# Schedule and placement tuning of an encoder kernel: engine choice for the w_out split, router softmax, SBUF and PSUM pool order, top-k pacing and activation-table preload around the expert phase

A Trainium2 kernel in Tile, reviewed for correctness before it was run.

## The reference

~~~python
import jax, jax.numpy as jnp
from jax import lax
import numpy as np
D_MODEL = 1024
BATCH = 1
SEQ = 512
DEPTH = 1
DEC_BATCH = 1
DEC_SEQ = 1024
PAST_LEN = 128
CONV_W = D_MODEL // 2
POOL_W = D_MODEL // 2
N_POOL_GROUPS = 4
POOL_GC = POOL_W // N_POOL_GROUPS
POOL_WINDOWS = (2, 4, 8, 16)
KERNEL_SIZE = 31
IN_COLS = 2 * CONV_W + POOL_W
N_EXPERTS = 16
CAPACITY_FACTOR = 2
D_EXPERT = 2 * D_MODEL
PLE_DIM = 256
EPS = 1e-6
kernel_name = "hybrid_conv_pool_ec_encoder"
def rmsnorm(x, g):
    xf = x.astype(jnp.float32)
    y = xf * lax.rsqrt(jnp.mean(xf * xf, axis=-1, keepdims=True) + EPS)
    return (y * g.astype(jnp.float32)).astype(x.dtype)
def layernorm(x, g, b):
    xf = x.astype(jnp.float32)
    mu = jnp.mean(xf, axis=-1, keepdims=True)
    var = jnp.mean(jnp.square(xf - mu), axis=-1, keepdims=True)
    y = (xf - mu) * lax.rsqrt(var + EPS)
    return (y * g.astype(jnp.float32) + b.astype(jnp.float32)).astype(x.dtype)
def conv_module(za, zg, conv_k, conv_b, ln_g, ln_b):
    u = za * jax.nn.sigmoid(zg)
    pad = KERNEL_SIZE // 2
    u = lax.conv_general_dilated(u, conv_k.astype(u.dtype), window_strides=(1,),
                                 padding=[(pad, pad)],
                                 dimension_numbers=("NWC", "WIO", "NWC"),
                                 feature_group_count=CONV_W)
    u = u + conv_b
    u = layernorm(u, ln_g, ln_b)
    return jax.nn.silu(u)
def centred_mean_minus_self(u, w):
    L = u.shape[1]
    uf = u.astype(jnp.float32)
    c = jnp.cumsum(uf, axis=1)
    c = jnp.concatenate([jnp.zeros_like(c[:, :1]), c], axis=1)
    t = jnp.arange(L)
    lo = jnp.maximum(t - w // 2, 0)
    hi = jnp.minimum(t + w // 2 - 1, L - 1)
    s = jnp.take(c, hi + 1, axis=1) - jnp.take(c, lo, axis=1)
    cnt = (hi - lo + 1).astype(jnp.float32)[None, :, None]
    return (s / cnt - uf).astype(u.dtype)
def pool_module(zp, pool_w, pool_scale):
    B, L, _ = zp.shape
    zg = zp.reshape(B, L, N_POOL_GROUPS, POOL_GC)
    pooled = jnp.stack([centred_mean_minus_self(zg[:, :, g], POOL_WINDOWS[g])
                        for g in range(N_POOL_GROUPS)], axis=2)
    y = jnp.einsum("blgc,gcd->blgd", pooled, pool_w) * pool_scale
    return y.reshape(B, L, POOL_W)
def expert_choice_moe(h, w_router, w_gate, w_up, w_down):
    B, L, D = h.shape
    n_tok = B * L
    t = h.reshape(n_tok, D)
    probs = jax.nn.softmax((t @ w_router).astype(jnp.float32), axis=-1)
    cap = CAPACITY_FACTOR * n_tok // N_EXPERTS
    gates, idx = lax.top_k(probs.T, cap)
    xe = jnp.take(t, idx, axis=0)
    a = jnp.einsum("ecd,edf->ecf", xe, w_gate)
    b = jnp.einsum("ecd,edf->ecf", xe, w_up)
    ye = jnp.einsum("ecf,efd->ecd", jax.nn.silu(a) * b, w_down)
    ye = ye * gates[..., None].astype(ye.dtype)
    out = jnp.zeros_like(t).at[idx.reshape(-1)].add(ye.reshape(-1, D))
    return out.reshape(B, L, D)
def run_trunk(x, p, norm1_g, w_in, conv_k, conv_b, conv_ln_g, conv_ln_b, pool_w, pool_scale,
              w_out, norm2_g, w_router, w_gate, w_up, w_down, w_ple, w_pg, b_pg, final_g):
    for i in range(DEPTH):
        h = rmsnorm(x, norm1_g[i])
        z = h @ w_in[i]
        za = z[..., :CONV_W]
        zg = z[..., CONV_W:2 * CONV_W]
        zp = z[..., 2 * CONV_W:]
        yc = conv_module(za, zg, conv_k[i], conv_b[i], conv_ln_g[i], conv_ln_b[i])
        yp = pool_module(zp, pool_w[i], pool_scale[i])
        x = x + jnp.concatenate([yc, yp], axis=-1) @ w_out[i]
        x = x + expert_choice_moe(rmsnorm(x, norm2_g[i]), w_router[i], w_gate[i], w_up[i], w_down[i])
        gate = jax.nn.sigmoid(x @ w_pg[i] + b_pg[i])
        x = x + gate * (p[i] @ w_ple[i])
    return rmsnorm(x, final_g)
def setup_inputs(seed: int = 0) -> dict:
    key = jax.random.key(seed)
    ks = jax.random.split(key, 24)
    f = jnp.float32
    nrm = lambda k, shape, scale: jax.random.normal(k, shape, f) * scale
    return {
        "x_prompt": nrm(ks[0], (BATCH, SEQ, D_MODEL), 1.0),
        "x_sample": nrm(ks[1], (DEC_BATCH, DEC_SEQ, D_MODEL), 1.0),
        "p_prompt": nrm(ks[2], (DEPTH, BATCH, SEQ, PLE_DIM), 1.0),
        "p_sample": nrm(ks[3], (DEPTH, DEC_BATCH, DEC_SEQ, PLE_DIM), 1.0),
        "norm1_g": 1.0 + nrm(ks[4], (DEPTH, D_MODEL), 0.02),
        "w_in": nrm(ks[5], (DEPTH, D_MODEL, IN_COLS), D_MODEL ** -0.5),
        "conv_k": nrm(ks[6], (DEPTH, KERNEL_SIZE, 1, CONV_W), KERNEL_SIZE ** -0.5),
        "conv_b": nrm(ks[7], (DEPTH, CONV_W), 0.02),
        "conv_ln_g": 1.0 + nrm(ks[8], (DEPTH, CONV_W), 0.02),
        "conv_ln_b": nrm(ks[9], (DEPTH, CONV_W), 0.02),
        "pool_w": nrm(ks[10], (DEPTH, N_POOL_GROUPS, POOL_GC, POOL_GC), POOL_GC ** -0.5),
        "pool_scale": 1.0 + nrm(ks[11], (DEPTH, N_POOL_GROUPS, POOL_GC), 0.1),
        "w_out": nrm(ks[12], (DEPTH, D_MODEL, D_MODEL), D_MODEL ** -0.5),
        "norm2_g": 1.0 + nrm(ks[13], (DEPTH, D_MODEL), 0.02),
        "w_router": nrm(ks[14], (DEPTH, D_MODEL, N_EXPERTS), D_MODEL ** -0.5),
        "w_gate": nrm(ks[15], (DEPTH, N_EXPERTS, D_MODEL, D_EXPERT), D_MODEL ** -0.5),
        "w_up": nrm(ks[16], (DEPTH, N_EXPERTS, D_MODEL, D_EXPERT), D_MODEL ** -0.5),
        "w_down": nrm(ks[17], (DEPTH, N_EXPERTS, D_EXPERT, D_MODEL), D_EXPERT ** -0.5),
        "w_ple": nrm(ks[18], (DEPTH, PLE_DIM, D_MODEL), PLE_DIM ** -0.5),
        "w_pg": nrm(ks[19], (DEPTH, D_MODEL, D_MODEL), D_MODEL ** -0.5),
        "b_pg": nrm(ks[20], (DEPTH, D_MODEL), 0.02),
        "final_g": 1.0 + nrm(ks[21], (D_MODEL,), 0.02),
    }
def reference(x_prompt, x_sample, p_prompt, p_sample, norm1_g, w_in, conv_k, conv_b, conv_ln_g,
              conv_ln_b, pool_w, pool_scale, w_out, norm2_g, w_router, w_gate, w_up, w_down,
              w_ple, w_pg, b_pg, final_g):
    y_prompt = run_trunk(x_prompt, p_prompt, norm1_g, w_in, conv_k, conv_b, conv_ln_g, conv_ln_b,
                         pool_w, pool_scale, w_out, norm2_g, w_router, w_gate, w_up, w_down,
                         w_ple, w_pg, b_pg, final_g)
    y_sample = run_trunk(x_sample, p_sample, norm1_g, w_in, conv_k, conv_b, conv_ln_g, conv_ln_b,
                         pool_w, pool_scale, w_out, norm2_g, w_router, w_gate, w_up, w_down,
                         w_ple, w_pg, b_pg, final_g)
    return (y_prompt, y_sample)
_drawn_inputs = setup_inputs
def setup_inputs(seed=0):
    import zlib
    import numpy as np
    out = dict(_drawn_inputs(seed))
    spreads = {}
    factors = {'norm1_g': 3.583,
     'conv_b': 3.83,
     'conv_ln_g': 5.438,
     'conv_ln_b': 6.709,
     'norm2_g': 4.704,
     'b_pg': 200.0,
     'final_g': 20.769}
    for name, (base, spread) in spreads.items():
        noise = np.random.default_rng([zlib.crc32(name.encode()), seed]).standard_normal(out[name].shape)
        drawn = base * np.exp(spread * noise) if base else spread * noise
        out[name] = __import__('jax').numpy.asarray(drawn.astype(out[name].dtype))
    for name, factor in factors.items():
        out[name] = (out[name] * factor).astype(out[name].dtype)
    return out
~~~

## The kernel before

This version passed the check below.

Parts that the change does not touch are left out, as marked.

~~~python
from contextlib import ExitStack
import concourse.bass as bass
from concourse import mybir
from concourse._compat import with_exitstack
F32 = mybir.dt.float32
F32R = mybir.dt.float32r
BF16 = mybir.dt.bfloat16
I32 = mybir.dt.int32
U32 = mybir.dt.uint32
AF = mybir.ActivationFunctionType
OP = mybir.AluOpType
AX = mybir.AxisListType
PSUM = bass.MemoryType.PSUM
SBUF = bass.MemoryType.SB
P = 128
D = 1024
KD = D // P
LP, LS = 512, 1024
T = LP + LS
CW = 512
KS = 31
NE = 16
FE = 2048
KF = FE // P
CP, CS = 64, 128
PLE = 256
EPS = 1e-6
NQ4 = 4
KP = 4 * NQ4
@with_exitstack
def encoder(ctx: ExitStack, tc, xp, xs_, pp, ps_, norm1_g, w_in, conv_k, conv_b, ln_g, ln_b, pool_w,
            pool_scale, w_out, norm2_g, w_router, w_gate, w_up, w_down, w_ple, w_pg, b_pg, final_g,
            yp, ys):
    nc = tc.nc
    ctx.enter_context(tc.manual_schedule())
    yT_d = tc.dram_tile([KD, P, T], F32, name="yT_d")
    acc_d = {"s": tc.dram_tile([LS, D], F32, name="acc_s"), "p": tc.dram_tile([LP, D], F32, name="acc_p")}
# ... lines 38 to 48 left out
    lft, rgt = ExitStack(), ExitStack()
    ctx.enter_context(lft)
    ctx.enter_context(rgt)
    def lpool(name, bufs, st=None):
        return (st or lft).enter_context(tc.tile_pool(name=name, bufs=bufs, side="left"))
    def rpool(name, bufs, st=None):
        return (st or rgt).enter_context(tc.tile_pool(name=name, bufs=bufs, side="right"))
    const = rpool("const", 1)
    small = rpool("small", 4)
    ident = const.tile([P, P], F32, name="ident")
    anti_s = const.tile([P, P], F32, name="anti_s")
    anti_p = const.tile([P, P], F32, name="anti_p")
    icnt = const.tile([P, 2, 4, 8], F32, name="icnt")
    nc.gpsimd.memset(icnt, 1.0)
    for g in range(4):
        h = 1 << g
        for i in range(h):
            nc.gpsimd.memset(icnt[:, 0, g, i:i + 1], 1.0 / (i + h))
        for i in range(h - 1):
            nc.gpsimd.memset(icnt[:, 1, g, i:i + 1], 1.0 / (2 * h - 1 - i))
    vT = const.tile([P, 32], F32, name="vT")
    kT = const.tile([P, 4, 32], F32, name="kT")
    g1T, g2T, cbT = vT[:, 0:8], vT[:, 8:16], vT[:, 16:20]
    lgT, lbT, psT = vT[:, 20:24], vT[:, 24:28], vT[:, 28:32]
    wr = const.tile([P, KD, NE], F32, name="wr")
    sel = const.tile([P, NE], F32, name="sel")
    idx_s = const.tile([P, NE], I32, name="idx_s")
    idx_p = const.tile([P, NE], I32, name="idx_p")
    idx_pp = const.tile([P, NE // 2], I32, name="idx_pp")
    gt_s = const.tile([P, NE], F32, name="gt_s")
    gt_p = const.tile([P, NE], F32, name="gt_p")
# ... lines 80 to 83 left out
    BLK = [LP, LP + 512, 0]
    OUT0 = [LP, LP + 496, 0]
    OUTN = [496, 528, 512]
    ROW = [LP + i * P for i in range(8)] + [i * P for i in range(4)]
    LN = [(0, 2), (2, 1), (3, 2), (5, 2), (7, 1), (8, 2), (10, 2)]
    ps_stack = ExitStack()
    ctx.enter_context(ps_stack)
    ps_z = ps_stack.enter_context(tc.tile_pool(name="psZ", bufs=5, space=PSUM))
    ps_ab = ExitStack()
    ctx.enter_context(ps_ab)
    ps_a = ps_ab.enter_context(tc.tile_pool(name="psA", bufs=1, space=PSUM))
    ps_m = ps_ab.enter_context(tc.tile_pool(name="psM", bufs=1, space=PSUM))
    wbig = lpool("wbig", 8)
    xTp = lpool("xT", 2)
    lf2 = ExitStack()
    ctx.enter_context(lf2)
    stg = lpool("stg", 4, lf2)
    lnp = lpool("ln", 1, lf2)
    ra = ExitStack()
    ctx.enter_context(ra)
    up = rpool("u", 2, ra)
    gp = rpool("gp", 2, ra)
# ... lines 106 to 108 left out
    jp = a1.tile([P, P], I32, name="jp")
    nc.gpsimd.iota(jp, pattern=[[1, P]], base=0, channel_multiplier=-1)
    nc.vector.tensor_scalar(ident, jp, 0.0, None, op0=OP.is_equal)
    def newton(v, y, n, eng):
        t = small.tile([P, 4], F32, name="nw_t")[:, :n]
        for _ in range(3):
            if n == 1 and eng is nc.vector:
                eng.scalar_tensor_tensor(t, y, v, y, op0=OP.mult, op1=OP.mult)
            else:
                eng.tensor_mul(t, y, y)
                eng.tensor_mul(t, t, v)
            eng.tensor_scalar(t, t, -0.5, 1.5, op0=OP.mult, op1=OP.add)
            eng.tensor_mul(y, y, t)
    def seed(v, n):
        si = small.tile([P, 4], F32, name="nw_i")[:, :n]
        y = small.tile([P, 4], F32, name="nw_y")[:, :n]
        nc.vector.tensor_scalar(si.bitcast(I32), v.bitcast(I32), 1, None, op0=OP.logical_shift_right)
        nc.vector.tensor_scalar(y.bitcast(I32), si.bitcast(I32), -1.0, float(0x5F3759DF), op0=OP.mult, op1=OP.add)
        return y
    XR, SSQ, RS = {}, {}, {}
    def x_load(t):
        if t in (2, 3):
            if t == 2:
                XR["23"] = gp.tile([P, 2, D], F32, name="u4", bufs=1)
            XR[t] = XR["23"][:, t - 2, :]
        else:
            XR[t] = stg.tile([P, D], F32, name="st")
        nc.sync.dma_start(XR[t], xrow(ROW[t], P))
    def x_sq(t, w):
        if t % w == 0:
            SSQ["x"] = small.tile([P, 4], F32, name="xsq")
        junk = a1.tile([P, D], BF16, name="junk")
        nc.scalar.activation(junk, XR[t], AF.Square, accum_out=SSQ["x"][:, t % w:t % w + 1])
    def x_rs(t, w, eng=nc.vector):
        v = SSQ.pop("x")[:, :w]
        nc.vector.tensor_scalar(v, v, 1.0 / D, EPS, op0=OP.mult, op1=OP.add)
        y = seed(v, w)
        newton(v, y, w, eng)
        for i in range(w):
            RS[t + i] = y[:, i:i + 1]
    def x_scale(t):
        if t < 4:
            nc.vector.tensor_scalar(XR[t], XR[t], RS.pop(t), None, op0=OP.mult)
        else:
            nc.scalar.activation(XR[t], XR[t], AF.Copy, scale=RS.pop(t))
    xTh, xTl = {}, {}
    def x_T(t, between=None):
        x = XR.pop(t)
        h, i = divmod(t, 2)
        if i == 0:
            xTh[h] = xTp.tile([P, KD, 256], F32R, name="xTh")
            xTl[h] = xTp.tile([P, KD, 256], F32R, name="xTl")
        for q in range(2):
            pt = ps_z.tile([P, 4, P], F32, name="pz")
# ... lines 163 to 170 left out
    WI, WRAW = {}, {}
    def wi_load(n):
        c, j = divmod(n, 3)
        if n % 4 < 2:
            WRAW[n] = lnp.tile([P, KD, P], F32, name=("lb", "sq")[n % 4])
        else:
            WRAW[n] = stg.tile([P, KD, P], F32, name="st")
        f = (4 + c, c, 8 + c)[j]
        nc.sync.dma_start(WRAW[n], w_in[0, :, f * P:(f + 1) * P].rearrange("(k p) n -> p k n", p=P))
    def wi_mul(n):
        nc.vector.tensor_mul(WRAW[n], WRAW[n], g1T[:, :, None].to_broadcast([P, KD, P]))
    def wi_hi(n):
        c, j = divmod(n, 3)
        if c not in WI:
            WI[c] = (wbig.tile([P, KD, 3 * P], F32R, name="wb"), wbig.tile([P, KD, 3 * P], F32R, name="wb"))
# ... lines 186 to 191 left out
    vraw = a1.tile([32, P], F32, name="vraw")
# ... lines 193 to 200 left out
    vraw2 = a1.tile([24, P], F32, name="vraw2")
    kraw = a1.tile([KS, CW], F32, name="pl")
# ... lines 203 to 206 left out
    pw = gp.tile([P, 544], F32, name="ws")[:, :512].rearrange("p (g d) -> p g d", g=4)
    nc.sync.dma_start(pw, pool_w[0].rearrange("g c d -> c g d"))
    nc.sync.dma_start(wr, w_router[0].rearrange("(k p) e -> p k e", p=P))
    pv = ps_m.tile([P, 512], F32, name="pm")
    nc.tensor.transpose(pv[:, 0:8], vraw[:8, :], ident[:8, :8])
    nc.vector.tensor_copy(g1T, pv[:, 0:8])
    def params():
        pv = ps_m.tile([P, 512], F32, name="pm")
# ... lines 215 to 242 left out
    diag = a1.tile([P, 4, 4, NQ4, 32], F32, name="diag")
    pwh = a1.tile([P, 4, P], F32R, name="pwh")
    pwl = a1.tile([P, 4, P], F32R, name="pwl")
    KS4 = {}
    def kshift():
        pk = ps_m.tile([P, 512], F32, name="pm")
# ... lines 249 to 253 left out
        t = KS4["t"] = yo.tile([P, 528], F32, name="yc")
# ... lines 255 to 263 left out
    def consts3():
        jq = a1.tile([P, P], I32, name="jp")
        nc.gpsimd.iota(jq, pattern=[[1, P]], base=0, channel_multiplier=1)
        jr = a1.tile([P, P], F32, name="vraw")
        nc.vector.tensor_scalar(anti_s, jq, 127.0, None, op0=OP.is_equal)
# ... lines 269 to 272 left out
        for k in range(KD):
            nc.vector.tensor_scalar(wr[:, k, :], wr[:, k, :], g2T[:, k:k + 1], None, op0=OP.mult)
    uhalo = a1.tile([P, 4, 31], F32, name="uhalo")
    zhalo = a1.tile([P, 4, 24], F32, name="zhalo")
    UOFF = [15, 31, 15]
    ZOFF = [8, 24, 8]
    U, Z, PZ = {}, {}, {}
    def z_mm(b, c, h, mid, job, it):
        hh = 2 * b + h
        pz = ps_z.tile([P, 2, 256], F32, name="pz")
        wh, wl = WI[c]
        for j in (0, 1, 2):
# ... lines 285 to 288 left out
            if j == 2:
                pq = ps_z.tile([P, 2, 256], F32, name="pz")
# ... lines 291 to 299 left out
    def z_out(b, c, h):
        if h == 0:
            U[b, c] = up.tile([P, 560], F32, name="u")
            Z[b, c] = zpp.tile([P, 544], F32, name="z")
# ... lines 304 to 313 left out
        sg = gp.tile([P, 256], F32, name="sg")
        nc.scalar.activation(sg, pz[:, 0, :], AF.Sigmoid)
        nc.vector.tensor_mul(U[b, c][:, UOFF[b] + h * 256:UOFF[b] + (h + 1) * 256], pz[:, 1, :], sg)
        nc.scalar.activation(Z[b, c][:, ZOFF[b] + h * 256:ZOFF[b] + (h + 1) * 256], pq[:, 0, :], AF.Copy)
# ... lines 318 to 324 left out
    CUT_V = (KP, KP + 7, KP + 11, KS)
# ... lines 326 to 328 left out
    def u_shift(b, c):
        w = min(OUTN[b], 512) + KP - 4
        U4[b, c] = gp.tile([P, 4, 524], F32, name="u4", bufs=1)
# ... lines 332 to 334 left out
    def taps_pe(b, c):
        u = U4.pop((b, c))
        m = min(OUTN[b], 512)
        pt = PT[b, c] = ps_z.tile([P, 512], F32, name="pz")
# ... lines 339 to 342 left out
    def taps_out(b, c):
        m = min(OUTN[b], 512)
        pt = PT[b, c]
        yc = PT[b, c] = yo.tile([P, 528], F32, name="yc")
        nc.scalar.activation(yc[:, :m], pt[:, :m], AF.Identity, bias=cbT[:, c:c + 1])
    def taps(b, c, part):
        n = OUTN[b]
        u, acc = U[b, c], ACC[b, c]
        for s in range(CUT_V[part], CUT_V[part + 1]):
            if s == KP:
                nc.vector.tensor_scalar(acc[:, :n], u[:, s:s + n], kT[:, c, s:s + 1], None, op0=OP.mult)
            else:
                nc.vector.scalar_tensor_tensor(acc[:, :n], u[:, s:s + n], kT[:, c, s:s + 1], acc[:, :n],
                                               op0=OP.mult, op1=OP.add)
        if part == 1 and n > 512:
            for s in range(KP):
                nc.vector.scalar_tensor_tensor(acc[:, 512:n], u[:, s + 512:s + n], kT[:, c, s:s + 1], acc[:, 512:n],
                                               op0=OP.mult, op1=OP.add)
    def conv0(b, c):
        n = OUTN[b]
# ... lines 363 to 366 left out
        for j in range(c + 1):
            m -= 1 << j
            s2 = gp.tile([P, 544], F32, name="ws")
            nc.gpsimd.tensor_add(s2[:, :m], s[:, 0:m], s[:, (1 << j):(1 << j) + m])
            s = s2
        ACC[b, c] = ps_a.tile([P, 1024], F32, name="acc")
        taps(b, c, 0)
        o = 8 - hf
        pl = a1.tile([P, 528], F32, name="pl")
        nc.vector.scalar_tensor_tensor(pl[:, :n], s[:, o:o + n], 1.0 / w, z[:, 8:8 + n],
                                       op0=OP.mult, op1=OP.subtract)
        if b != 1:
            e = small.tile([P, 8], F32, name="edge")
            nc.vector.tensor_mul(e[:, :hf], s[:, o:o + hf], icnt[:, 0, c, :hf])
            nc.vector.tensor_sub(pl[:, :hf], e[:, :hf], z[:, 8:8 + hf])
        if b != 0 and hf > 1:
            e = small.tile([P, 8], F32, name="edge")
# ... lines 384 to 387 left out
    def conv1(b, c):
        n = OUTN[b]
        pl = PL[b, c]
        plh = a1.tile([P, 528], F32R, name="plh")
        pll = a1.tile([P, 528], F32R, name="pll")
# ... lines 393 to 399 left out
    def conv_out(b, c):
# ... lines 401 to 405 left out
        if n > m:
            nc.vector.tensor_scalar(yc[:, m:n], acc[:, m:n], cbT[:, c:c + 1], None, op0=OP.add)
        nc.gpsimd.dma_start(yT_d[c, :, OUT0[b]:OUT0[b] + n], yc[:, :n])
    def pool_mm(b, c, room=None):
        plh, pll = PL.pop((b, c))
        yq = gp.tile([P, 544], F32, name="ws")
        n = OUTN[b]
        pm = ps_m.tile([P, 512], F32, name="pm")
# ... lines 414 to 420 left out
    def ln_steps(q):
        t0, nt = LN[q]
        r0, n = ROW[t0], nt * P
        lb = lnp.tile([P, 4, 256], F32, name="lb")
# ... lines 425 to 427 left out
        xn = lnp.tile([P, 1024], F32, name="sq")
        st = small.tile([P, 2, 8], F32, name="ln_st")
        for t in range(nt):
            px = ps_z.tile([P, 512], F32, name="pz")
# ... lines 432 to 438 left out
        v = small.tile([P, 2], F32, name="ln_v")[:, :nt]
        nc.vector.tensor_scalar(v, st[:, :nt, 1], EPS, None, op0=OP.add)
        r = seed(v, nt)
        newton(v, r, nt, nc.gpsimd)
        nb = small.tile([P, 2], F32, name="ln_nb")[:, :nt]
        nc.gpsimd.tensor_mul(nb, st[:, :nt, 0], r)
        nc.gpsimd.tensor_scalar(nb, nb, -1.0, 0.0, op0=OP.mult, op1=OP.add)
        yield
        for t in range(nt):
# ... lines 448 to 450 left out
        po = [ps_z.tile([P, 2, 256], F32, name="pz") for _ in range(2)]
# ... lines 452 to 456 left out
        for c in range(4):
            x = po[c // 2][:, c % 2, :n]
            nc.scalar.activation(sg[:, c, :n], x, AF.Sigmoid, scale=lgT[:, c:c + 1], bias=lbT[:, c:c + 1])
            nc.scalar.activation(lb[:, c, :n], x, AF.Identity, scale=lgT[:, c:c + 1], bias=lbT[:, c:c + 1])
            if c == 1:
                yield
        nc.vector.tensor_mul(lb[:, :, :n], lb[:, :, :n], sg[:, :, :n])
        nc.gpsimd.dma_start(src, lb[:, :, :n])
        yield
    YR = {}
    def y_load(h):
        r0 = ROW[2 * h]
        YR[h] = [stg.tile([P, 4, 256], F32, name="st") for _ in range(2)]
        for j, t in enumerate(YR[h]):
            nc.sync.dma_start(t, yT_d[4 * j:4 * j + 4, :, r0:r0 + 256].rearrange("k p t -> p k t"))
    def y_prep(h):
        xTh[6 + h] = xTp.tile([P, KD, 256], F32R, name="xTh")
        xTl[6 + h] = xTp.tile([P, KD, 256], F32R, name="xTl")
        for j, t in enumerate(YR.pop(h)):
            a, l = xTh[6 + h][:, 4 * j:4 * j + 4, :], xTl[6 + h][:, 4 * j:4 * j + 4, :]
            nc.scalar.activation(a, t, AF.Copy)
            nc.vector.tensor_sub(l, t, a.bitcast(F32))
    WO, WOR = {}, {}
    def wo_load(k):
        WOR[k] = stg.tile([P, D], F32, name="st")
        nc.sync.dma_start(WOR[k], w_out[0, k * P:(k + 1) * P, :])
    def wo_split(k):
        if k % 3 == 0:
            WO[k // 3] = (wbig.tile([P, 3, D], F32R, name="wb"), wbig.tile([P, 3, D], F32R, name="wb"))
        h, l = WO[k // 3][0][:, k % 3, :], WO[k // 3][1][:, k % 3, :]
        r = WOR.pop(k)
        nc.scalar.activation(h, r, AF.Copy)
        nc.vector.tensor_sub(l, r, h.bitcast(F32))
    LATER = (4, 5, 6, 7, 10, 11)
    X, O, HT, LG, PR, RR = {}, {}, {}, {}, {}, {}
    rows = []
    def row(j):
        return rows[j // 3][:, j % 3, :]
    def h2_row(i):
        return row(4 + i % 2)
    def w_load(i):
        X[i] = row(i % 4)
        nc.sync.dma_start(X[i], xrow(ROW[i], P))
    def w_mm(i, n, part):
        h, tt = divmod(i, 2)
        yh, yl = xTh[6 + h], xTl[6 + h]
        if part == 0:
            O[i, n] = ps_z.tile([P, 512], F32, name="pz")
        o = O[i, n]
# ... lines 506 to 515 left out
    def x1_sq(i, c=slice(0, D)):
        if i not in SSQ:
            SSQ[i] = small.tile([P, 2], F32, name="ssq")
# ... lines 519 to 521 left out
    def x1_rs(i):
        v = small.tile([P, 1], F32, name="rr_v")
        q = SSQ.pop(i)
        if i == 11:
            nc.vector.tensor_add(q[:, 0:1], q[:, 0:1], q[:, 1:2])
        nc.vector.tensor_scalar(v, q[:, 0:1], 1.0 / D, EPS, op0=OP.mult, op1=OP.add)
        y = seed(v, 1)
        newton(v, y, 1, nc.vector if i == 11 else nc.gpsimd)
        r = small.tile([P, 1], F32, name="rr")
        nc.gpsimd.tensor_copy(r, y)
        RR[i] = r
    def x1_T(i, n):
        if n == 0:
            HT[i] = htp.tile([P, KD, P], F32, name="x1T")
        pt = ps_t.tile([P, 4, P], F32, name="pt")
# ... lines 537 to 544 left out
    def route(i):
        ht = HT.pop(i)
        if not LG:
            LG["t"] = ps_s.tile([P, 512], F32, name="sm")
            nc.vector.memset(LG["t"][:, P:3 * P], 0.0)
        lp = LG["t"][:, P * (1 + i % 2):P * (2 + i % 2)]
        for kk in range(2):
            for j in range(4):
                k = 4 * kk + j
                nc.tensor.matmul(lp[32 * j:32 * j + NE, :], wr[:, k, :], ht[:, k, :], start=(kk == 0), stop=(kk == 1),
                                 skip_group_check=True)
        LG[i, "p"] = ht[:, 0, :]
        nc.scalar.activation(LG[i, "p"], lp, AF.Copy)
    def route_sum(i):
        LG[i] = LG["t"][:, i % 4 * NE:(i % 4 + 1) * NE]
        nc.tensor.matmul(LG[i], LG.pop((i, "p")), sel, start=True, stop=True)
    def softmax(i):
        pl, r = LG.pop(i), RR[i]
        nm = small.tile([P, 1], F32, name="nm")
        nc.vector.tensor_reduce(nm, pl, axis=AX.X, op=OP.max, negate=True)
        nc.vector.tensor_mul(nm, nm, r)
        pr = prb[:, i % 2, 32:48] if i in LATER else small.tile([P, NE], F32, name="pr")
        sm = small.tile([P, 1], F32, name="sum")
        nc.scalar.activation(pr, pl, AF.Exp, bias=nm, scale=r, accum_out=sm)
        nc.vector.reciprocal(sm, sm)
        nc.vector.tensor_scalar(pr, pr, sm, None, op0=OP.mult)
        PR[i] = pr
    def probs_T(i):
        pr = PR.pop(i)
        pt = ps_t.tile([P, 512], F32, name="pt")
        o, j = (prS, i % 4) if i < 8 else (prP, i % 2)
        c = slice(j * P, (j + 1) * P)
        if i in LATER:
            nc.tensor.transpose(pt[:48, :P], prb[:, i % 2, :], ident)
            nc.scalar.activation(o[32:48, c], pt[32:48, :P], AF.Copy)
        else:
            nc.tensor.transpose(pt[:NE, :P], pr, ident)
# ... lines 582 to 594 left out
    SA = {}
    def merge_T(key, f):
        pt = ps_t.tile([P, 512], F32, name="pt")
        for v in range(2):
            nc.tensor.transpose(pt[:, v * 48:(v + 1) * 48], f[:, v, :], ident[:48, :48])
        SA[key] = small.tile([P, 2, 48], F32, name="mrg")
        nc.vector.tensor_copy(SA[key], pt[:, :96].rearrange("p (v n) -> p v n", v=2))
    def merge(key, split, anti, gt, ix):
        sa = SA.pop(key)
        pr = ps_t.tile([P, 512], F32, name="pt")
# ... lines 605 to 607 left out
        m = small.tile([P, NE], F32, name="mrm")
        d = small.tile([P, NE], F32, name="mrd")
# ... lines 610 to 615 left out
    XG = {}
    def gather(e, parts="sp"):
        if e >= NE:
            return
        for g, ix in (("s", idx_s[:, e:e + 1]), ("p", idx_pp[:, e // 2:e // 2 + 1])):
            if g in parts and (g == "s" or e % 2 == 0):
                XG[e, g] = xep.tile([P, D], F32, name="xg_" + g)
                nc.gpsimd.indirect_dma_start(out=XG[e, g], out_offset=None, in_=h2_d[g],
                                             in_offset=bass.IndirectOffsetOnAxis(ap=ix, axis=0))
    def pair_idx():
        nc.vector.tensor_copy(idx_pp[:CP, :], idx_p[:CP, 0::2])
        nc.vector.tensor_copy(idx_pp[CP:, :], idx_p[CP:, 1::2])
    XT = {}
    XW = CP + CS + CP
    def own(e):
        return (0, CP, 0) if e % 2 == 0 else (CP, 0, CS)
    def turn(e, q, psum):
        if e >= NE:
            return
        if q == 0:
            if e % 2 == 0:
                XT[e] = (xep.tile([P, KD, 2, XW], F32R, name="xTe"), xep.tile([P, KD, XW], BF16, name="xTb"))
# ... lines 638 to 649 left out
        for j, k in enumerate(ks):
            nc.scalar.activation(xT[:, k, 0, cols], pt[:, j, cols], AF.Copy, scale=g2T[:, k:k + 1])
            nc.vector.scalar_tensor_tensor(xT[:, k, 1, cols], pt[:, j, cols], g2T[:, k:k + 1],
                                           xT[:, k, 0, cols].bitcast(F32), op0=OP.mult, op1=OP.subtract)
        xh, o = xT[:, 2 * q:2 * q + 2, 0, cols].bitcast(F32), xb[:, 2 * q:2 * q + 2, cols]
        if e == 0:
            nc.gpsimd.tensor_copy(o, xh)
        else:
            nc.scalar.activation(o, xh, AF.Copy)
# ... lines 659 to 662 left out
    def turn0(q):
        turn(0, q, lambda: ps_t.tile([P, 512], F32, name="pt").rearrange("p (j c) -> p j c", j=2))
    YL, YP = [20, 22], [23]
    LN_AT = {}
# ... lines 667 to 676 left out
    for it in range(24):
# ... lines 678 to 750 left out
        ln_at(it, "e")
    rawp = hlp = hlp2 = None
    units = []
    for e in range(NE):
# ... lines 755 to 763 left out
    NU = len(units)
    QS = [(u, q) for u in range(NU) for q in range(4)]
    NQ = len(QS)
    RAW, HL = {}, {}
    def load(u, pieces=range(4)):
# ... lines 769 to 771 left out
        if 0 in pieces:
            RAW[u] = rawp.tile([P, KF, 512] if down else [P, KD, D], F32, name="raw")
# ... lines 774 to 778 left out
    def split_hi(qi):
        if qi >= NQ:
            return
        u, q = QS[qi]
        raw = RAW[u]
        if units[u][1] in "gu":
            src = raw[:, :, q * 256:(q + 1) * 256]
            shape = [P, KD, 256]
        elif units[u][1:3] == ("d", NE - 1):
            src = raw[:, 4 * q:4 * q + 4, :]
            shape = [P, 4, 512]
        else:
            src = raw[:, 2 * q:2 * q + 2, :]
            shape = [P, 2, D]
        h = hlp.tile(shape, F32R, name="wh")
        nc.scalar.activation(h, src, AF.Copy)
        HL[qi] = (h, src, shape)
    def split_lo(qi):
# ... lines 797 to 800 left out
        l = hlp2.tile(shape, BF16, name="wl")
# ... lines 802 to 808 left out
    def ple_load():
# ... lines 810 to 812 left out
        WPL["r"] = pep.tile([P, 2, D], F32, name="wp")
        nc.sync.dma_start(WPL["r"], w_ple[0].rearrange("(k p) n -> p k n", p=P))
        WPL["p"] = xep.tile([P, 12, PLE], F32, name="xTe")
        nc.sync.dma_start(WPL["p"][:, 0:4, :], pp[0, 0].rearrange("(t p) c -> p t c", p=P))
        nc.sync.dma_start(WPL["p"][:, 4:12, :], ps_[0, 0].rearrange("(t p) c -> p t c", p=P))
    def ple_split():
        WPL["h"] = pep.tile([P, 2, D], F32R, name="wph")
        WPL["l"] = pep.tile([P, 2, D], F32R, name="wpl")
        nc.scalar.activation(WPL["h"], WPL["r"], AF.Copy)
        nc.gpsimd.tensor_sub(WPL["l"], WPL["r"], WPL["h"].bitcast(F32))
        WPL["o"] = pep.tile([P, 2, D], F32, name="wp")
    def ple_T(i):
        pt = ps_t.tile([P, 4, P], F32, name="pt")
        for k in range(2):
            nc.tensor.transpose(pt[:, k, :], WPL["p"][:, i, k * P:(k + 1) * P], ident)
        ph = pep.tile([P, 2, P], F32R, name="ph", bufs=3)
        pl = pep.tile([P, 2, P], F32R, name="pl", bufs=3)
        nc.scalar.activation(ph, pt[:, 0:2, :], AF.Copy)
        px = WPL["p"][:, i, :].rearrange("p (k t) -> p k t", k=2)
        nc.scalar.activation(px, pt[:, 0:2, :], AF.Copy)
        nc.gpsimd.tensor_sub(pl, px, ph.bitcast(F32))
        PT2[i] = (ph, pl)
    def ple_mm(i, n):
        ph, pl = PT2[i]
        c = slice(n * 512, (n + 1) * 512)
        o = PT2[i, n] = ps_z.tile([P, 512], F32, name="pz")
# ... lines 839 to 851 left out
    AT = {}
    def at(g, f, *a):
        AT.setdefault(g, []).append((f, a))
    rb, rp, lpo = ExitStack(), ExitStack(), ExitStack()
    ctx.enter_context(lpo)
    def open_b():
        nonlocal ps_t, ps_s, htp, tkp, xep, prb, prS, prP
        ra.close()
        ps_ab.close()
        ps_t = ps_ab.enter_context(tc.tile_pool(name="psT", bufs=2, space=PSUM))
        ps_s = ps_ab.enter_context(tc.tile_pool(name="psS", bufs=1, space=PSUM))
        xep = rpool("xe", 1)
        rgt.enter_context(rb)
        htp = rpool("ht", 2, rb)
        tkp = rpool("tk", 1, rb)
        rgt.enter_context(rp)
        prb = tkp.tile([P, 2, 48], F32, name="prb")
        prS = tkp.tile([48, 512], F32, name="prS")
        prP = tkp.tile([48, 256], F32, name="prP")
        nc.gpsimd.memset(prb, 0.0)
        nc.gpsimd.memset(prS, 0.0)
        nc.gpsimd.memset(prP, 0.0)
    LISTS = []
    def list_add(name):
        pr, cap = (prS, CS) if name == "s" else (prP, CP)
        f = tkp.tile([48, 2, P], F32, name="f" + name)
        ind = tkp.tile([48, P], U32, name="i" + name)
        LISTS.append((topk_steps(pr, f, ind, cap), name))
        FL[name] = f
    FL = {}
    credit = [0.0]
    def topk(budget, seg):
        credit[0] = credit[0] + budget if LISTS else 0.0
        while credit[0] > 0 and LISTS:
            g, name = LISTS[0]
            cost = next(g, None)
            if cost is not None:
                credit[0] -= cost
                continue
            LISTS.pop(0)
            if name == "s":
                at(seg + 3, merge_T, "s", FL["s"])
                at(seg + 5, merge, "s", 512, anti_s, gt_s, idx_s)
                at(seg + 5, gather, 0, "s")
            else:
                at(seg + 1, merge_T, "p", FL["p"])
                at(seg + 2, merge, "p", 256, anti_p, gt_p, idx_p)
                at(seg + 2, pair_idx)
                at(seg + 2, gather, 0, "p")
    def weights():
        nonlocal hlp, hlp2, rawp
        lft.close()
        hlp = lpool("hl", 4)
        hlp2 = lpool("hl2", 6)
        rawp = lpool("raw", 2)
        WPL["o2"] = lpool("po", 1, lpo).tile([P, 2, D], F32, name="wo2")
    OB = 14
    for i in range(12):
        a = 4 * i
        at(a + 1, x1_half, i, 0)
        at(a + 3, x1_half, i, 1)
        t = max(a + 2, OB + 2 * i)
        at(t, x1_T, i, 0)
        if i < 11:
            at(a + 3, x1_sq, i)
            at(max(a + 5, t + 1), x1_T, i, 1)
            at(a + 5, x1_rs, i)
        else:
            at(a + 1, x1_sq, i, slice(0, 512))
            at(a + 3, x1_sq, i, slice(512, D))
            at(a + 4, x1_T, i, 1)
            at(a + 4, x1_rs, i)
        at(max(a + 5, t + 2), route, i)
        at(max(a + 5, t + 2) + 1, route_sum, i)
        at(max(a + 6, t + 3), softmax, i)
        at(max(a + 7, t + 1), h2_out, i)
        if i < 8:
            at(max(a + 12, t + 1), w_load, i + 4)
        at(t + 5 if i not in (7, 11) else a + 7 + i // 11, probs_T, i)
        if i == 7:
            at(a + 7, list_add, "s")
        elif i == 11:
            at(a + 8, list_add, "p")
    for g, f, a in ((-1, conv_out, (2, 2)), (-1, u_shift, (2, 3)), (4, taps_pe, (2, 3)), (0, conv0, (2, 3)), (5, pool_mm, (2, 2)),
                    (6, conv1, (2, 3)), (8, conv2, (2, 3)), (8, conv_out, (2, 3)), (6, pool_mm, (2, 3)), (10, open_b, ()),
                    (5, y_load, (2,)), (11, y_prep, (2,)), (14, y_load, (3,)), (20, y_prep, (3,)),
                    (24, y_load, (4,)), (25, y_prep, (4,)), (28, y_load, (5,)), (33, y_prep, (5,)),
                    (33, ple_load, ()), (41, ple_split, ()), (50, weights, ()),
                    (62, split_hi, (0,)), (64, split_lo, (0,)), (64, split_hi, (1,)), (66, split_lo, (1,)),
                    (79, split_hi, (2,)),
                    (68, turn0, (0,)), (69, turn0, (1,)), (68, turn0, (2,)), (70, turn0, (3,))):
        at(g, f, *a)
    for q, steps in ((3, (0, -1)), (4, (4, 10, 6, 6, 10, 10)),
                     (5, (15, 13, 14, 14, 16, 16)), (6, (17, 22, 25, 21, 24, 23))):
        for g in steps:
            at(g, next, lns[q])
    for i in range(12):
        at(43 + i if i < 3 else 43 + 2 * i, ple_T, i)
        at(49 + 2 * i, ple_out, i)
    for q in range(8):
        at((52, 58, 55, 52, 62, 64, 68, 97)[q], load, q // 4, (q % 4,))
    z_out(2, 3, 1)
    conv2(2, 2)
    y_prep(1)
    rows += [wbig.tile([P, 3, D], F32, name="wb") for _ in range(2)]
    for i in range(4):
        w_load(i)
    seg = -1
    while seg < 72 or LISTS or seg <= max(AT, default=0):
        if 0 <= seg < 48:
            w_mm(seg // 4, seg % 4 // 2, seg % 2)
        elif 48 <= seg < 72:
            ple_mm(*divmod(seg - 48, 2))
        for f, a in AT.pop(seg, []):
            f(*a)
        topk(2.35 if seg < 48 else 1.25, seg)
        seg += 1
    ps_ab.close()
    ps_stack.close()
    lpo.close()
    rp.close()
    rb.close()
    X2, XTT = {}, {}
    xtp = None
    def t_T(i, q, pt):
        for k in range(4):
            d = 4 * q + k
            nc.tensor.transpose(pt[:, k, :], X2[i][:, d * P:(d + 1) * P], ident)
    def t_split(i, q, pt):
        if xtp is None:
            if "x" not in XTT:
                XTT["x"] = (xep.tile([P, 2, 2, 4, P], F32R, name="xTe"), xep.tile([P, 2, 4, P], BF16, name="xTb"))
            XTT[i, q] = h, l, b = XTT["x"][0][:, i, 0], XTT["x"][0][:, i, 1], XTT["x"][1][:, i]
        else:
            XTT[i, q] = h, l, b = (xtp.tile([P, 4, P], F32R, name="x2h"), xtp.tile([P, 4, P], F32R, name="x2l"),
                                   xtp.tile([P, 4, P], BF16, name="x2b"))
        nc.scalar.activation(h, pt, AF.Copy)
        nc.vector.tensor_sub(l, pt, h.bitcast(F32))
        nc.scalar.activation(b, h.bitcast(F32), AF.Copy)
    def x2_load(i, c):
        X2[i] = rx[:, 2 * (i % 8):2 * (i % 8) + 2, :].rearrange("p a b -> p (a b)")
        nc.sync.dma_start(X2[i][:, c], rows_of(acc_d, ROW[i], P)[:, c])
    with ExitStack() as sc:
        hep = rpool("he", 1, sc)
        ev = rpool("ev", 2, sc)
        ev1 = rpool("ev1", 1, sc)
        ps_g = sc.enter_context(tc.tile_pool(name="psG", bufs=2, space=PSUM))
        ps_d = sc.enter_context(tc.tile_pool(name="psD", bufs=1, space=PSUM))
        hT = None
        sil = None
        S = Pp = None
        def gu_mm(e, qi):
            h, l = HL.pop(qi)
            xT, xb = XT[e]
            pg = ps_g.tile([P, 2, 512], F32, name="pg")
            c = slice(own(e)[0], own(e)[0] + 192)
            for f in range(2):
                for k in range(KD):
                    nc.tensor.matmul(pg[:, f, 0:384].rearrange("p (a t) -> p a t", a=2), h[:, k, f * P:(f + 1) * P],
                                     xT[:, k, :, c], start=(k == 0), stop=False)
            for f in range(2):
                for k in range(KD):
                    nc.tensor.matmul(pg[:, f, 0:192], l[:, k, f * P:(f + 1) * P], xb[:, k, c],
                                     start=False, stop=(k == KD - 1))
            return pg
        WL = []
        def h_cols(e):
            return (128, 0) if e % 2 == 0 else (0, 128)
        def down_mm(e, hf, q, qi):
            nonlocal S, Pp
            h, l = HL.pop(qi)
            if hf == 0 and q == 0:
                S = ps_d.tile([P, 2, 512], F32, name="S")
                Pp = ps_d.tile([P, 2, 512], F32, name="Pp")
# ... lines 1026 to 1054 left out
        LA = 3
        def gu_out(kind, e, hf, q, pg, between):
            nonlocal hT, sil
            f0 = 8 * hf + 2 * q
            t = ev.tile([P, 2, 192], F32, name="t")
            nc.scalar.activation(t, pg[:, :, 192:384], AF.Copy)
            nc.vector.tensor_add(t, pg[:, :, 0:192], t)
            sg = ev.tile([P, 2, 192], F32, name="sg")
            if kind == "g":
                between()
                if q == 0:
                    sil = ev1.tile([P, KD, 192], F32, name="sil")
                nc.scalar.activation(sg, t, AF.Sigmoid)
                nc.vector.tensor_mul(sil[:, 2 * q:2 * q + 2, :], t, sg)
            else:
                if hf == 0 and q == 0:
                    hT = (hep.tile([P, KF, 384], F32R, name="hT"), hep.tile([P, KF, 192], BF16, name="hTb"))
                nc.vector.tensor_mul(sg, t, sil[:, 2 * q:2 * q + 2, :])
                last = hf == 1 and q == 3
                if not last:
                    between()
                hh = hT[0][:, f0:f0 + 2, :]
# ... lines 1077 to 1084 left out
        YT = []
        def down_out(e, hf, q, between):
# ... lines 1087 to 1089 left out
            if hf == 0 or e < NE - 1:
                YE[0] = ev1.tile([P, D], F32, name="ye_s")
                YE[1] = ev1.tile([CP, D], F32, name="ye_p")
# ... lines 1093 to 1095 left out
            for n in cs:
                t = ev1.tile([CP, 512], F32, name="yt")
                nc.scalar.activation(t, Pp[CP:, n, :], AF.Copy, scale=gt_p[CP:, e:e + 1])
                nc.vector.scalar_tensor_tensor(YE[1][:, n * 512:(n + 1) * 512], Pp[:CP, n, :], gt_p[:CP, e:e + 1], t,
                                               op0=OP.mult, op1=OP.add)
            c = slice(cs[0] * 512, (cs[-1] + 1) * 512)
            for g, src, ix in (("s", YE[0], idx_s[:, e:e + 1]), ("p", YE[1], idx_p[:CP, e:e + 1])):
                nc.gpsimd.indirect_dma_start(out=acc_d[g], out_offset=bass.IndirectOffsetOnAxis(ap=ix, axis=0),
                                             in_=src[:, c], in_offset=None, element_offset=c.start,
                                             compute_op=OP.add)
        YE = {}
        late = None
        for qi in range(NQ - 4):
# ... lines 1109 to 1118 left out
            elif kind == "d":
                if qi == NQ - 5:
                    pt = ps_g.tile([P, 2, 512], F32, name="pg")
# ... lines 1122 to 1127 left out
            if late:
                late(between)
            elif not (kind == "d" and hf == 0 and q == 0):
                between()
            late = nxt
            if qi == NQ - 6:
                rx = rawp.tile([P, KF, 512], F32, name="raw")
                for i in range(2):
                    x2_load(i, slice(0, 512))
            if kind == "d" and 1 <= 4 * hf + q <= 4:
                turn(e + 1, 4 * hf + q - 1, lambda: ps_g.tile([P, 2, 512], F32, name="pg"))
# ... lines 1139 to 1144 left out
    with ExitStack() as sd:
# ... lines 1146 to 1149 left out
        ps_o = sd.enter_context(tc.tile_pool(name="psO2", bufs=4, space=PSUM))
        ps_t = sd.enter_context(tc.tile_pool(name="psT3", bufs=4, space=PSUM))
        PL, DONE, O = {}, [], {}
# ... lines 1153 to 1155 left out
        def p_load(i):
            if i < 12:
                PL[i] = rows.tile([P, D], F32, name="pl2")
                nc.sync.dma_start(PL[i], ple_d[ROW[i]:ROW[i] + P, :])
        def t_turn(i, qs):
            if i < 12:
                for q in qs:
                    pt = ps_t.tile([P, 4, P], F32, name="pt3")
                    t_T(i, q, pt)
                    t_split(i, q, pt)
        def t_mm(i, n, c, ks):
            if ks[0] == 0:
                O[i, n] = ps_o.tile([P, 512], F32, name="po2")[:, :c.stop - c.start]
# ... lines 1169 to 1176 left out
        def t_out(i, x2, r):
            if i < 10:
                nc.vector.scalar_tensor_tensor(x2, x2, r, fg, op0=OP.mult, op1=OP.mult)
            else:
                nc.scalar.activation(x2, x2, AF.Copy, scale=r)
# ... lines 1182 to 1184 left out
        bpg = cst.tile([P, D], F32, name="bpg")
        fg = cst.tile([P, D], F32, name="fg")
# ... lines 1187 to 1195 left out
        for i in range(12):
# ... lines 1197 to 1200 left out
            ssq = small.tile([P, 3], F32, name="ssq2")
            for n in range(len(cuts) - 1):
# ... lines 1203 to 1208 left out
                g = tmp.tile([P, 512], F32, name="g")[:, :m]
                nc.vector.tensor_add(g, o, bpg[:, c])
                nc.scalar.activation(g, g, AF.Sigmoid)
                nc.vector.tensor_mul(g, g, pl[:, c])
                nc.vector.tensor_add(x2[:, c], x2[:, c], g)
# ... lines 1214 to 1218 left out
            v = small.tile([P, 1], F32, name="ssq")
            nc.vector.tensor_reduce(v, ssq[:, :len(cuts) - 1], axis=AX.X, op=OP.add)
            nc.vector.tensor_scalar(v, v, 1.0 / D, EPS, op0=OP.mult, op1=OP.add)
            r = seed(v, 1)
            newton(v, r, 1, nc.gpsimd if i < 11 else nc.vector)
            if i < 11:
                DONE.append((i, x2, r))
                if i == 10:
                    nc.vector.tensor_mul(x2, x2, fg)
            else:
                nc.scalar.activation(x2[:, 0:512], x2[:, 0:512], AF.Copy, scale=r)
                nc.vector.scalar_tensor_tensor(x2[:, 768:], x2[:, 768:], r, fg[:, 768:], op0=OP.mult, op1=OP.mult)
                nc.vector.tensor_scalar(x2[:, 512:768], x2[:, 512:768], r, None, op0=OP.mult)
                nc.scalar.dma_start(yrow(ROW[i], P)[:, 0:512], x2[:, 0:512])
                nc.sync.dma_start(yrow(ROW[i], P)[:, 512:], x2[:, 512:])
_INS = ["x_prompt", "x_sample", "p_prompt", "p_sample", "norm1_g", "w_in", "conv_k", "conv_b", "conv_ln_g",
        "conv_ln_b", "pool_w", "pool_scale", "w_out", "norm2_g", "w_router", "w_gate", "w_up", "w_down",
        "w_ple", "w_pg", "b_pg", "final_g"]
_OUTS = [((1, LP, D), "float32"), ((1, LS, D), "float32")]
def kernel(**inputs):
# ... lines 1239 to 1245 left out
    for name in _INS:
        a = _np.ascontiguousarray(inputs[name])
        arrays[f"in_{name}_dram"] = a
        args.append(nc.dram_tensor(f"in_{name}_dram", a.shape, _mybir.dt.from_np(a.dtype), kind="ExternalInput").ap())
    for i, (shape, dtype) in enumerate(_OUTS):
        dt = _mybir.dt.from_np(_np.dtype(dtype))
        args.append(nc.dram_tensor(f"out_{i}_dram", shape, dt, kind="ExternalOutput").ap())
# ... lines 1253 to 1257 left out
~~~

## The change

The change shortens the passage from the output projection and router into the expert phase. It moves the low-part subtraction of the w_out split to GpSimd, and opens the weight staging pool first. It also swaps the PSUM pools. The top-k work gets a larger budget per segment, the transposes of the first expert's tokens are spread over four segments, and a dummy Sigmoid loads its activation table after the last Exp.

~~~diff
--- before.py
+++ after.py
@@ -485,9 +485,9 @@
             WO[k // 3] = (wbig.tile([P, 3, D], F32R, name="wb"), wbig.tile([P, 3, D], F32R, name="wb"))
         h, l = WO[k // 3][0][:, k % 3, :], WO[k // 3][1][:, k % 3, :]
         r = WOR.pop(k)
         nc.scalar.activation(h, r, AF.Copy)
-        nc.vector.tensor_sub(l, r, h.bitcast(F32))
+        nc.gpsimd.tensor_sub(l, r, h.bitcast(F32))
     LATER = (4, 5, 6, 7, 10, 11)
     X, O, HT, LG, PR, RR = {}, {}, {}, {}, {}, {}
     rows = []
     def row(j):
@@ -561,9 +561,9 @@
     def softmax(i):
         pl, r = LG.pop(i), RR[i]
         nm = small.tile([P, 1], F32, name="nm")
         nc.vector.tensor_reduce(nm, pl, axis=AX.X, op=OP.max, negate=True)
-        nc.vector.tensor_mul(nm, nm, r)
+        nc.vector.tensor_scalar(nm, nm, r, None, op0=OP.mult)
         pr = prb[:, i % 2, 32:48] if i in LATER else small.tile([P, NE], F32, name="pr")
         sm = small.tile([P, 1], F32, name="sum")
         nc.scalar.activation(pr, pl, AF.Exp, bias=nm, scale=r, accum_out=sm)
         nc.vector.reciprocal(sm, sm)
@@ -900,12 +900,15 @@
                 at(seg + 2, gather, 0, "p")
     def weights():
         nonlocal hlp, hlp2, rawp
         lft.close()
+        rawp = lpool("raw", 2)
         hlp = lpool("hl", 4)
         hlp2 = lpool("hl2", 6)
-        rawp = lpool("raw", 2)
         WPL["o2"] = lpool("po", 1, lpo).tile([P, 2, D], F32, name="wo2")
+    def sig_table():
+        t = small.tile([P, 1], F32, name="nm")
+        nc.scalar.activation(t, g1T[:, 0:1], AF.Sigmoid)
     OB = 14
     for i in range(12):
         a = 4 * i
         at(a + 1, x1_half, i, 0)
@@ -926,9 +929,9 @@
         at(max(a + 6, t + 3), softmax, i)
         at(max(a + 7, t + 1), h2_out, i)
         if i < 8:
             at(max(a + 12, t + 1), w_load, i + 4)
-        at(t + 5 if i not in (7, 11) else a + 7 + i // 11, probs_T, i)
+        at(t + 5 if i < 7 else a + 8 if i > 7 else a + 7, probs_T, i)
         if i == 7:
             at(a + 7, list_add, "s")
         elif i == 11:
             at(a + 8, list_add, "p")
@@ -938,9 +941,10 @@
                     (24, y_load, (4,)), (25, y_prep, (4,)), (28, y_load, (5,)), (33, y_prep, (5,)),
                     (33, ple_load, ()), (41, ple_split, ()), (50, weights, ()),
                     (62, split_hi, (0,)), (64, split_lo, (0,)), (64, split_hi, (1,)), (66, split_lo, (1,)),
                     (79, split_hi, (2,)),
-                    (68, turn0, (0,)), (69, turn0, (1,)), (68, turn0, (2,)), (70, turn0, (3,))):
+                    (67, turn0, (0,)), (68, turn0, (1,)), (69, turn0, (2,)), (70, turn0, (3,)),
+                    (56, sig_table, ())):
         at(g, f, *a)
     for q, steps in ((3, (0, -1)), (4, (4, 10, 6, 6, 10, 10)),
                      (5, (15, 13, 14, 14, 16, 16)), (6, (17, 22, 25, 21, 24, 23))):
         for g in steps:
@@ -963,9 +967,9 @@
         elif 48 <= seg < 72:
             ple_mm(*divmod(seg - 48, 2))
         for f, a in AT.pop(seg, []):
             f(*a)
-        topk(2.35 if seg < 48 else 1.25, seg)
+        topk(2.9 if seg < 48 else 1.25, seg)
         seg += 1
     ps_ab.close()
     ps_stack.close()
     lpo.close()
@@ -994,10 +998,10 @@
     with ExitStack() as sc:
         hep = rpool("he", 1, sc)
         ev = rpool("ev", 2, sc)
         ev1 = rpool("ev1", 1, sc)
+        ps_d = sc.enter_context(tc.tile_pool(name="psD", bufs=1, space=PSUM))
         ps_g = sc.enter_context(tc.tile_pool(name="psG", bufs=2, space=PSUM))
-        ps_d = sc.enter_context(tc.tile_pool(name="psD", bufs=1, space=PSUM))
         hT = None
         sil = None
         S = Pp = None
         def gu_mm(e, qi):
~~~

## The check

The check is the build for the chip, then a run in the instruction-level simulator with its race detector on. The run must end, and the outputs must be finite and agree with the reference within bounds. The ways it can end:

A. it passes
B. a data race: two accesses to the same memory (SBUF, PSUM or DRAM) that nothing orders, a PSUM bank conflict among them
C. a semaphore race: a wait that different increments can meet, or an increment or clear that is not ordered with a wait and can change what the wait sees
D. deadlock or hang: instructions wait on each other for ever, whether the build finds the cycle, the simulator stops, or the run times out
E. NaN or inf turns up in an output or on the way
F. wrong values: finite, but they differ from the reference by more than the check allows
G. a read of memory that was never written or still holds another tile's data, or an access out of bounds
H. the build refuses the kernel: no space, an operand or instruction that the hardware rules do not allow, or a check of the builder such as low-precision accumulation
I. the chip stops the program with an error

## The review, before the run

**Left-side SBUF pools in `weights()`.** This deserves the least trust, because new pools lie over old ones while work is still in flight.
- The closed pools are `wbig`, 8 x 12 KiB at 0–96, and `xT`, 4 x 8 KiB at 96–128.
- The new order is raw 0–64, hl 64–96, hl2 96–120, po 120–128. The total is 128 KiB as before, and `po` is still last, so `lpo.close()` still pops the top.
- The `w_out` tiles should hold wbig slots 0–5 (0–72 KiB). Their last reader is `w_mm(11, …)` at segment 47, and the first `load` is at 52.
- `rows` should hold slots 6 and 7 (72–96). By `at(max(a + 7, t + 1), h2_out, i)`, `h2_out(11)` comes at 51, one segment after the pool closes.
- Before the change raw lay over those bytes and was loaded from 52. Now hl does, and `split_hi(0)` comes at 62. The same release tracking covers a wider gap for those bytes.

**PSUM pools.**
- `ps_d` is 2 tiles x 2 banks and `ps_g` is 2 bufs x 2 banks, so all 8 banks are used as before.
- `ps_d` now takes banks 0–3, over psZ. `ps_g` takes 4–7, over the last psZ bank, psT and psS.
- The last users are `ple_out(11)` at 71 and `turn0(3)` at 70. Both precede `ps_ab.close()`.
- `gu_mm` opens each bank with `start=(k == 0)`, so stale written-bits do not matter there. `down_mm` is partly hidden and unchanged; both old and new banks had earlier matmul writes.

**Timing of `turn0`.**
- `XT[0]` takes the single `xTe` slot that `WPL["p"]` holds. Its last accessor in view is `ple_T(11)` at 43 + 22 = 65. `turn0(0)` at 67 is later, so the slot wait points backward and there is no cycle.
- `turn0(0)` also needs `gather(0, "p")` emitted earlier. List p is added at 52 and runs at 1.25 per segment; the gather follows two segments after it ends.
- Eight rounds over 256 columns at about 1 µs each end near 59, so the gather falls near 61. The step costs are hidden, so this is an estimate.
- The larger budget (2.9) only lets list s end earlier, so it cannot delay p. q order 0, 1, 2, 3 is safe: q = 0 still allocates.

**Top-k and earlier merge of "s".**
- `list_add("s")` stays at 35, after `probs_T(7)` in the same list. `h2_out(7)` is also at 35, so `h2_d["s"]` is completely emitted before any gather.
- `merge_T`, `merge` and `gather` are still queued for later segments, in that order.

**`probs_T` shift.**
- Tiles 8, 9, 10 move from 39, 43, 47 to 40, 44, 48. Tiles 7 and 11 stay at 35 and 52.
- `prb` half 0: softmax 6 at 30, read at 31; softmax 10 at 46, read at 48. Half 1: softmax 7 at 34, read at 35; softmax 11 at 50, read at 52. No overwrite precedes its read.
- `probs_T(11)` is appended before `list_add("p")` at 52.

**`wo_split` on GpSimd.** All operands are in SBUF. `ple_split` already writes F32R from `nc.gpsimd.tensor_sub`, so dtype and rounding have a precedent.

**`softmax`.** `tensor_scalar(nm, nm, r, None, op0=OP.mult)` uses a [P,1] pointer scalar and gives the same product as `tensor_mul`.

**`sig_table`.** It reads `g1T`, which was written early. It writes a [P,1] tile under tag `nm` (4 bufs) at 56, after the last softmax at 50. The tile is never read, like `junk`. It leaves no value behind that anything uses.

**Semaphores.** None are written by hand. Tile emits them all.

**Numerics.** No formula changes, so routing and sums should stay as they were.

Chances: A 0.90, B 0.02, C 0.01, D 0.02, E 0.005, F 0.015, G 0.01, H 0.015, I 0.005.

Forecast: A.

## The result

The version passed the check.

## An earlier try

An earlier version of this change deadlocked:

~~~text
DeadlockException: Deadlock detected!
Tile pz_5593 (needed by I-5594, InstMatmult from kernel.py::840) is waiting for a slot of tag 'pz' (without tag= or offset=, a tile's tag is its name) of pool 'psZ' (bufs=5); all of that tag's slots are held by pz_5518, pz_5528, pz_5549, pz_5561, pz_5583.
If the tiles on a line above must be live at the same time, raise bufs= for their tag or give some of them another tag.
  line 1257, in kernel: with _tile.TileContext(nc) as tc:
~~~

From that version to this one:

~~~diff
--- before.py
+++ after.py
@@ -895,21 +895,21 @@
                 at(seg + 5, gather, 0, "s")
             else:
                 at(seg + 1, merge_T, "p", FL["p"])
                 at(seg + 2, merge, "p", 256, anti_p, gt_p, idx_p)
                 at(seg + 2, pair_idx)
                 at(seg + 2, gather, 0, "p")
     def weights():
         nonlocal hlp, hlp2, rawp
         lft.close()
+        rawp = lpool("raw", 2)
         hlp = lpool("hl", 4)
         hlp2 = lpool("hl2", 6)
-        rawp = lpool("raw", 2)
         WPL["o2"] = lpool("po", 1, lpo).tile([P, 2, D], F32, name="wo2")
     def sig_table():
         t = small.tile([P, 1], F32, name="nm")
         nc.scalar.activation(t, g1T[:, 0:1], AF.Sigmoid)
     OB = 14
     for i in range(12):
         a = 4 * i
         at(a + 1, x1_half, i, 0)
         at(a + 3, x1_half, i, 1)
@@ -947,19 +947,19 @@
         at(g, f, *a)
     for q, steps in ((3, (0, -1)), (4, (4, 10, 6, 6, 10, 10)),
                      (5, (15, 13, 14, 14, 16, 16)), (6, (17, 22, 25, 21, 24, 23))):
         for g in steps:
             at(g, next, lns[q])
     for i in range(12):
         at(43 + i if i < 3 else 43 + 2 * i, ple_T, i)
         at(49 + 2 * i, ple_out, i)
     for q in range(8):
-        at((50, 57, 53, 52, 60, 62, 66, 97)[q], load, q // 4, (q % 4,))
+        at((52, 58, 55, 52, 62, 64, 68, 97)[q], load, q // 4, (q % 4,))
     z_out(2, 3, 1)
     conv2(2, 2)
     y_prep(1)
     rows += [wbig.tile([P, 3, D], F32, name="wb") for _ in range(2)]
     for i in range(4):
         w_load(i)
     seg = -1
     while seg < 72 or LISTS or seg <= max(AT, default=0):
         if 0 <= seg < 48:
~~~

## Which parts matter

Each of these was run through the same check:

- the change without its part at lines 489 to 489 (from `nc.vector.tensor_sub(l, r, h.bitcast(F32))`) of the kernel before: passed the check
- the change without its part at lines 565 to 565 (from `nc.vector.tensor_mul(nm, nm, r)`) of the kernel before: passed the check
- the change without its part at lines 967 to 999 (from `topk(2.35 if seg < 48 else 1.25, seg)`) of the kernel before: passed the check

## Why

As far as the printed code shows, the change holds because every new position in the schedule still comes later in code than the last use of the tiles, or of any tile of the closed pools, whose bytes it takes over.

**Left pools in `weights()`.**
- This assumes left pools stack upward from 0 and slots are taken in turn. `wbig` (8 × 12 KiB) and `xT` (4 × 8 KiB) then fill 0–128 KiB.
- `rows` should hold the last two `wbig` slots, 72–96 KiB, and `rows[1]` 84–96. `h2_row(11)` is `row(5)`, inside `rows[1]`.
- For i = 11, `at(max(a + 7, t + 1), h2_out, i)` gives segment 51. That is one segment after `lft.close()` runs at 50, so closing the pool is not the last use of its bytes.
- The new order puts raw at 0–64, hl at 64–96, hl2 at 96–120 and po at 120–128.
- The first raw write, at 52, falls on `w_out` tiles last read by `w_mm` at 47. The first hl write is `split_hi(0)` at 62, after 51.

**What the earlier try shows.**
- It kept hl, hl2, raw, which puts raw slot 0 at 56–88 KiB, overlapping `rows[1]` at 84–88. It also issued the first `load` at 50.
- In code order that load stood before `h2_out(11)` at 51, the last user in view of `rows[1]`. `row(5)` itself lies at 92–96, outside raw slot 0, but a tile is released whole, after all its accessors.
- A DMA on the sync queue that waits for a later instruction can hold up everything queued behind it.
- The report names a `ple_mm`-area matmul waiting for a sixth `pz` while five are held. The holders are earlier in code than the waiter. If they are products of `ple_mm`, the `ple_out` calls that free at least the first of them also precede the waiter, so something must have stalled those readers.
- The early load is the natural candidate. The bodies of `h2_out`, `load` and `ple_out` are left out, so the full cycle is an inference.
- This version changed both things at once: raw opens first, and the load is back at 52. The kernel before passed with the old order and 52, without the other edits. The present version with only one of the two repairs is not run.

**`turn0` at 67.**
- `XT[0]` needs the `xTe` slot that `WPL["p"]` holds; `ple_T(11)` at 43 + 22 = 65 still reads and writes it.
- At 65 the `turn0` entry would be appended before `ple_T(11)`. Its `xTe` write on ScalarE would then wait for work behind it in the same queue. That slip is not run.
- `turn0(0)` also needs `gather(0, "p")` traced first. The version with the part at 967 to 999 undone uses the budget 2.35, keeps 67, and passed, so the larger budget is not what makes 67 late enough.

**PSUM order.** `ps_d` now covers banks 0–3 and `ps_g` 4–7. Both open after `ps_ab.close()` and `ps_stack.close()`. The same run also restored the old pool order and passed, so each order has passed the check, the old one with budget 2.35 and the new one with 2.9.

**Later `probs_T`.** `prb` half 0 is written by `softmax(10)` at 46 and read at 48; half 1 is written by `softmax(11)` at 50 and read at 52. The preceding reads, at 31 and 35, are earlier. `probs_T(11)` is registered before `list_add("p")` at 52. Their order inside segment 52 does not decide anything, because `list_add` only queues the steps and `topk` is called after all of the segment's entries. A `probs_T(11)` in a later segment than `list_add("p")` could let top-k steps be traced before the last columns are written; not run.

**Engine and instruction choice.** `wo_split` on GpSimd touches only SBUF, and `WPL["l"]` was already produced that way in F32R. `tensor_scalar(nm, nm, r, …)` computes the same product with a [P, 1] scalar. Undoing either passed, so neither carries correctness.

**`sig_table`.** It reads `g1T` and writes a tile nobody reads.

No timing is shown, so whether any edit saves time is not settled.

## On a chip

A simulator pass leaves open whether the edits are faster on trn2, and nothing shown measures that. The GpSimd subtraction has two SBUF inputs and can contend with VectorE for the shared port pair, according to the Trainium skill, "SBUF — State Buffer". Whether the `Sigmoid` table load really falls at `sig_table` depends on load placement that the code does not show.

## The review in hindsight

The forecast was right. The deciding step was the pool paragraph, which laid out byte ranges and noted that "`h2_out(11)` comes at 51, one segment after the pool closes", with the first `load` at 52 and `split_hi(0)` at 62. These are the numbers on which the earlier deadlock most likely turned, and the review named this place as least trustworthy.

The closing remark, "The same release tracking covers a wider gap", is correct only for the bytes of `rows`: by default each `raw` tile still waits for all users of `wbig`, `h2_out(11)` at 51 among them. It also leaves unsaid what a narrow or negative gap does. The release wait protects the data, and if the new write stands before the last old use in code, that wait can become a deadlock. The earlier try fits that pattern.

One real weakness is the top-k estimate, "about 1 µs each end near 59". The step costs are in left-out lines, and nothing shows the budget to be in microseconds. The review said it was an estimate; the pass, with either budget, is what closes it.

The checks of `turn0` against `ple_T(11)` at 65, and of `prb` reuse, were counted correctly.

## What to carry to other kernels

Pool order decides which old tiles lie under which new ones, so review reordered pools and moved loads as one change. A tool report over a starved slot tag names where the stall showed; if the holders' readers already stand earlier in code, look for what stalled those readers.
